# A change to a kernel

A Trainium2 kernel in raw Bass. Each change is traced through the code before it is run; then its result is given, and at the end why.

## The inputs

From the reference program:

~~~python
D_MODEL = 1024
BATCH = 1
SEQ = 512
DEPTH = 2
GRID_W = 64
CTX_LEN = 256
HEAD_DIM = 64
N_HEADS_A = 8
N_KV_A = 2
N_HEADS_B = 8
N_KV_B = 2
BRANCH_WIDTH = 512
CONV_K = 3
WINDOW = 128
Q_BLOCK = 128
N_BRANCH = 3
N_EXPERTS = 16
EXPERT_HIDDEN = 1024
CAPACITY_FACTOR = 2
ROPE_BASE = 10000.0
EPS = 1e-6
NEG_INF = -1e30
KV_A = N_KV_A * HEAD_DIM
KV_B = N_KV_B * HEAD_DIM
KV_END = 2 * KV_A + 2 * KV_B
OFF_QA = KV_END
OFF_QB = OFF_QA + N_HEADS_A * HEAD_DIM
OFF_CONV = OFF_QB + N_HEADS_B * HEAD_DIM
OFF_GATE = OFF_CONV + 3 * BRANCH_WIDTH
PROJ_WIDTH = OFF_GATE + N_BRANCH * D_MODEL
DEPTH_2 = 1
A_HEAD_DIM = 64
A_HEADS_PER_GROUP = 4
A_GROUPS = ((128, 1), (512, 4), (2048, 16))
A_HEADS = A_HEADS_PER_GROUP * len(A_GROUPS)
A_WIDTH = A_HEADS * A_HEAD_DIM
A_OUT = A_HEADS_PER_GROUP * A_HEAD_DIM
A_ROT_DIM = A_HEAD_DIM // 4
A_ROPE_THETA = 500000.0
B_HEADS = 8
B_NOPE = 64
B_ROPE = 32
B_QK = B_NOPE + B_ROPE
B_V = 64
B_Q_RANK = 512
B_KV_RANK = 256
B_ROPE_THETA = 10000.0
def setup_inputs(seed=0):
    out = dict(first_inputs(seed))
    for name, value in second_inputs(seed + 1).items():
        if name != "x":
            out[name + "_2"] = value
    return out
def setup_inputs(seed=0):
    import zlib
    import numpy as np
    out = dict(_drawn_inputs(seed))
    spreads = {}
    factors = {'g_mix': 3.532,
     'g_ffn': 4.627,
     'qg_a': 8.0,
     'kg_a': 8.0,
     'qg_b': 8.0,
     'kg_b': 8.0,
     'sink_b': 8.0,
     'b_gate_2': 64.0,
     'mla_q_norm_2': 22.68,
     'norm_mix_pre_2': 6.072,
     'mla_kv_norm_2': 8.0,
     'w_o_a_2': 3.127,
     'norm_mix_post_2': 8.0,
     'norm_mlp_pre_2': 8.0,
     'norm_mlp_post_2': 21.702}
    for name, (base, spread) in spreads.items():
        noise = np.random.default_rng([zlib.crc32(name.encode()), seed]).standard_normal(out[name].shape)
        drawn = base * np.exp(spread * noise) if base else spread * noise
        out[name] = __import__('jax').numpy.asarray(drawn.astype(out[name].dtype))
    for name, factor in factors.items():
        out[name] = (out[name] * factor).astype(out[name].dtype)
    return out
~~~

## The kernel

This version passes the check below. Parts that the changes do not touch are left out, as marked.

~~~python
from contextlib import ExitStack
import numpy as np
import concourse.bass as bass
from concourse import mybir
F32 = mybir.dt.float32
BF16 = mybir.dt.bfloat16
F32R = mybir.dt.float32r
U32 = mybir.dt.uint32
ALU = mybir.AluOpType
ACT = mybir.ActivationFunctionType
AX = mybir.AxisListType.X
D = 1024
# ... lines 13 to 15 left out
KD = 8
# ... lines 17 to 21 left out
KEPT = 3
def constants():
    f = np.float32
    p = np.arange(128)
    parts = {}
# ... lines 27 to 37 left out
    inv = (f(10000.0) ** (-np.arange(16, dtype=f) / f(16))).astype(f)
    ang = np.concatenate([(t // 64).astype(f)[:, None] * inv, (t % 64).astype(f)[:, None] * inv], 1).astype(f)
    turned = p.reshape(2, 2, 2, 16).transpose(0, 2, 1, 3).reshape(128)
    parts["cos1"], parts["sin1"] = (np.ascontiguousarray(t[turned]) for t in tables(ang, 0, 32, 64, 128))
    inv = (f(500000.0) ** (-(np.arange(8, dtype=f) * f(2.0) / f(16)))).astype(f)
    c2, s2 = tables((t.astype(f)[:, None] * inv).astype(f), 0, 8, 64, 128)
# ... lines 44 to 50 stand in the diff
    mw = near(128, -128, 256)
    i, j = p[:, None], p[None, :]
    m0 = np.concatenate([np.where(np.abs(4 * (i - j) + d) <= 64, 0.0, NEG) for d in range(3, -4, -1)], 1).astype(f)
    m1 = np.where(np.abs(i - j) <= 64, 0.0, NEG).astype(f)
    m2 = np.where((i - j) % 4 == 0, 0.0, NEG).astype(f)
# ... lines 56 to 58 left out
    at, off = {}, 0
    for n, a in parts.items():
        at[n] = (off, a.shape[1])
# ... lines 62 to 71 left out
    def up(self, stage, *name):
        self.n += 1
        assert self.settled or (stage, name) not in self.value
        self.value[stage, name] = self.n
        return self.sem, 1
    def at(self, stage, *name):
        return self.sem, self.value[stage, name] if self.settled else 1
class Banks:
    def __init__(self, tiles):
        self.tiles, self.of, self.held = tiles, {}, {}
# ... lines 82 to 84 left out
    def take(self, key, *freed):
        tile, when = self.queue.pop(0)
        self.queue.append((tile, freed))
        self.of[key] = tile
        return tile, when
    def hold(self, key, *freed):
        tile, when = self.queue.pop(0)
        self.held[key] = (tile, freed)
        self.of[key] = tile
        return tile, when
    def back(self, key):
        self.queue.append(self.held.pop(key))
class Tally:
    def then_inc(self, sem, by):
        return self
    def wait_ge(self, sem, value):
        return self
    def matmul(self, *a, **k):
        return self
    transpose = activation = tensor_tensor = scalar_tensor_tensor = tensor_scalar = matmul
    tensor_copy = tensor_reduce = reciprocal = max = match_replace = memset = dma_start = stream_shuffle = matmul
    max_index = indirect_dma_start = matmul
# ... lines 107 to 109 left out
    def wait_ge(self, sem, value):
        if self.counts.get(id(sem), 0) < value:
            self.counts[id(sem)] = value
            self.e.wait_ge(sem, value)
# ... lines 114 to 125 left out
class SeenVector(Seen):
    def __init__(self, e):
        super().__init__(e)
# ... lines 129 to 135 stand in the diff
        self.pieces, self.units, self.n, self.unit, self.plain, self.heads = [], [], 0, {}, {}, set()
    def split(self, name, cols, *pieces):
        first, size = self.n, 0
        for srcs, many in pieces:
            self.pieces.append(self.slots.add(srcs, many, "split", self.n))
# ... lines 141 to 146 left out
    def raw(self, name, srcs, many, *freed):
        self.plain[name] = len(self.pieces)
        self.pieces.append(self.slots.add(srcs, many, "plain", freed))
class Slots:
    def __init__(self, aps, sems, once=0, first=None):
        self.aps, self.sems, self.count, self.n, self.turn = aps, sems, [0] * len(sems), 0, len(aps) - once
        self.first = first or range(len(aps))
    def add(self, srcs, many, kind, what):
# ... lines 155 to 160 left out
def piece(*srcs):
    k, n, a = srcs[0].shape[0] // 128, srcs[0].shape[1], len(srcs)
    return [(lambda b, i=i: b[:, 0:k * n * a].rearrange("p (k a n) -> p k a n", k=k, a=a)[:, :, i],
             src.rearrange("(k p) n -> p k n", p=128)) for i, src in enumerate(srcs)], k * n * a
# ... lines 165 to 172 left out
def build(nc, I, cst, cmask, crope, at, out):
    ctx = ExitStack()
    with ctx:
# ... lines 176 to 181 left out
        AR = lambda a, n: arena[:, a:a + n]
# ... lines 183 to 186 left out
        tmp = sb("tmp", 5632)
        C = sb("consts", cst.shape[1])
        K = lambda n: C[:, at[n][0]:at[n][0] + at[n][1]]
        MB = sb("maskb", NMASK, BF16)
        ones = sb("ones", 128)
        PT = sb("PT", 256)
        mod = sb("mod", 2 * 96)
# ... lines 194 to 202 left out
        whole = ctx.enter_context(nc.psum_tensor("ps", [128, 4096], F32))
        bank = Banks([whole[:, 1024 * i:1024 * i + 1024] for i in range(4)])
# ... lines 205 to 215 left out
        halves = Slots([ring[:, i * 1024:(i + 1) * 1024] for i in range(2 * KEPT)], s_h)
        SIG = []
        def signals(*names):
            made = [Signal(sem(n)) for n in names]
            SIG.extend(made)
            return made
        p_pt, p_xt, p_mod, p_modt, dn, p_bo, p_n, a_hd, a_sc, a_tr, a_pv, p_br, p_rt, p_xs, e_in, e_tr, e_dn, e_cb, p_out = signals(
            "p_pt", "p_xt", "p_mod", "p_modt", "dn", "p_bo", "p_n", "a_hd", "a_sc", "a_tr", "a_pv", "p_br", "p_rt", "p_xs",
            "e_in", "e_tr", "e_dn", "e_cb", "p_out")
# ... lines 225 to 232 stand in the diff
            pass
        def dense_memory(n):
# ... lines 235 to 285 left out
        ident = K("ident")
        colA = lambda r: PT[:, r:r + 1]
        colB = lambda r: PT[:, 128 + r:129 + r]
# ... lines 289 to 295 stand in the diff
        raw2 = [tmp[:, 2304 + i * 768:3072 + i * 768] for i in range(2)]
        work = [tmp[:, i * 768:(i + 1) * 768] for i in range(5)]
        stat = [sm[:, 8 * i:8 * i + 8] for i in range(8)]
        xload = AR(R1, 6144).rearrange("p (c d) -> p c d", c=6)
        QO = AR(6144, 6144).rearrange("p (c t) -> p c t", c=8)
# ... lines 301 to 314 left out
        L_ = [AR(R2 + 768 * i, 768) for i in range(4)]
        affT = aff[:, 0:96].rearrange("p (t e) -> p t e", t=6)
        TAKE, PICK = aff[:, 96:112].bitcast(U32), aff[:, 112:144]
        BEST, FOUND, INDEX = L_[3][0:48, 0:64], L_[3][0:48, 64:128].bitcast(U32), L_[3][0:48, 128:192]
        wrv = wr[:, 0:256].rearrange("p (l k e) -> p l k e", l=2, k=8)
        def mod_source(m):
# ... lines 321 to 326 stand in the diff
                return piece(wb)
            half = wb.rearrange("(g c p) n -> g p c n", g=2, p=64)
            return [(lambda b, g=g: b[64 * g:64 * g + 64, 0:4 * n].rearrange("p (k n) -> p k n", k=4), half[g])
                    for g in (0, 1)], 4 * n
# ... lines 331 to 341 stand in the diff
            jobs += [(("r", 2 + 4 * a + c), head_halves(w_in, 512 + 512 * a + 64 * c, 256)) for a in (0, 1) for c in range(4)]
            jobs += [(("c", fp, part, f), column(w_in, 1536 + 512 * part + 256 * fp + 128 * f))
                     for fp in (0, 1) for part in (1, 2, 0) for f in (0, 1)]
            X.split(jobs[0][0], 128, jobs[0][1])
# ... lines 346 to 353 stand in the diff
                for d in range(KD):
                    t = 8 * br + d
                    if d % 2 == 0:
                        gate(t + 1)
                    if d % 2:
# ... lines 359 to 365 stand in the diff
        def expert_loads(l):
            found = []
            def add(name, src, *freed):
                srcs = [(lambda b: b, src.rearrange("(p k) n -> p (k n)", k=2)) if l else
                        (lambda b: b.rearrange("p (k n) -> p k n", k=2), src.rearrange("(k p) n -> p k n", p=128))]
# ... lines 371 to 418 left out
        def free_of(X, p):
            kind, what = X.pieces[p][3:5]
# ... lines 421 to 457 left out
        def sp_dense(e, X, before, between=None):
# ... lines 459 to 515 left out
        def pe_aside(e, X, name, what, M, kn, o, last, key, *freed):
# ... lines 517 to 522 left out
            e.wait_ge(*lo.at(X.key, X.units[u][1] - 1))
            for k in range(kn):
                e.wait_ge(*d_xl.at(X.key, what, k))
                for p, (w, h) in enumerate(((wh, m.XH), (wh, m.XL), (wl, m.XH))):
                    for n in (0, 1):
                        i = e.matmul(ps[0:M, 256 * n:256 * n + 256], w[:, k, o:o + M], h[:, 2 * k + n, 512:768],
                                     start=k == 0 and p == 0 and n == 0, stop=k == kn - 1 and p == 2, skip_group_check=True)
            if last:
                i.then_inc(*dn.up(X.key, u))
            else:
# ... lines 533 to 544 stand in the diff
            for g in range(4):
# ... lines 546 to 582 stand in the diff
                    e.wait_ge(*p_n.at(stage, k - 2))
                dst = bufs[k % 2]
# ... lines 585 to 590 left out
            e.activation(seen(dst[:, 0:T]), src, ACT.Square).then_inc(*n_sq.up(stage, k))
# ... lines 592 to 638 left out
        def act_start(e):
# ... lines 640 to 643 left out
            e.dma_start(sink[:, :], I["sink_b"].rearrange("l h -> (l h)").rearrange("(o n) -> o n", o=1).broadcast_to([128, 16])).then_inc(s_sk, 16)
            for l in (0, 1):
                e.dma_start(wrv[:, l], I["w_router"][l].rearrange("(k p) e -> p k e", p=128)).then_inc(s_r, 16)
            e.wait_ge(*d_st.at("st", "PT"))
            e.activation(sm[:, 0:16], PT[:, 128:144], ACT.Sigmoid).then_inc(*c_st.up("st", "sig"))
            for k in range(0, KD, 2):
                e.wait_ge(*p_xt.at("st", k))
                e.activation(XT[:, k, :], bank.of["xt", k][:, 0:T0], ACT.Copy).then_inc(*c_st.up("st", "xt", k))
            e.wait_ge(*c_st.at("st", "xt", 6))
            e.wait_ge(*d_st.at("st", "xt", 7))
            e.wait_ge(*d_st.at("st", "eps"))
# ... lines 655 to 661 stand in the diff
            e.memset(eps[:, :], EPS).then_inc(*d_st.up("st", "eps"))
            e.memset(cs[:, :], 0.0).then_inc(*d_st.up("st", "cs0"))
            e.memset(wr[:, 256:272], 0.0).then_inc(*d_st.up("st", "wr0"))
            e.wait_ge(*p_pt.at("st"))
            e.tensor_copy(PT[:, :], bank.of["pt"][:, 0:256]).then_inc(*d_st.up("st", "PT"))
            e.wait_ge(*c_st.at("st", "sig"))
            e.wait_ge(*d_st.at("st", "cs0"))
            e.tensor_tensor(csv[:, :, 0:2], PT[:, 128:144].rearrange("p (w k) -> p k w", w=2),
                            sm[:, 0:16].rearrange("p (w k) -> p k w", w=2), ALU.mult).then_inc(*d_st.up("st", "cs"))
            for k in range(1, KD, 2):
                e.wait_ge(*p_xt.at("st", k))
                e.tensor_copy(XT[:, k, :], bank.of["xt", k][:, 0:T0]).then_inc(*d_st.up("st", "xt", k))
            e.wait_ge(s_sk, 16)
# ... lines 675 to 681 stand in the diff
            e.wait_ge(s_rows, 16 * len(row_sources))
            e.transpose(ps[:, 0:128], rows[:, 0:128], ident)
            e.transpose(ps[:, 128:256], rows[:, 128:256], ident).then_inc(*p_pt.up("st"))
# ... lines 685 to 692 left out
            e.wait_ge(*d_st.at("st", "cs"))
# ... lines 694 to 696 left out
            for k in range(KD):
                pe_square(e, "n0", k, KD, T0, sqr[k % 2])
                for _ in range(1 + k % 2):
                    m += 1
                    pe_mod(e, m)
# ... lines 702 to 711 stand in the diff
                for w, (a, b) in enumerate(segs(T0)):
                    e.wait_ge(*d_y.at(X.key, k, w))
                    e.activation(m.XH[:, k, a:b], raw2[k % 2][:, a:b], ACT.Identity,
                                 bias=mcol(l, 0, k, w)).then_inc(*c_xh.up(X.key, "mod", k, w))
        def dve_split_mod(e, l, norm):
            m, X = MD[l], WX[l]
            def low(k):
                for w, (a, b) in enumerate(segs(T0)):
                    e.wait_ge(*c_xh.at(X.key, "mod", k, w))
                    e.scalar_tensor_tensor(out=m.XL[:, k, a:b], in0=raw2[k % 2][:, a:b], scalar=mcol(l, 0, k, w),
                                           in1=m.XHf[:, k, a:b], op0=ALU.add, op1=ALU.subtract).then_inc(*d_xl.up(X.key, "mod", k, w))
# ... lines 723 to 761 left out
        def dve_rope(e, stage, n, T, M, sin, dst, lo_, normed, swap=SWAP16):
# ... lines 763 to 770 left out
            e.wait_ge(*d_z.at(stage, n))
            if normed:
                e.tensor_tensor(y[:, 0:NX], y[:, 0:NX], z[:, 0:NX], ALU.add).then_inc(*d_s.up(stage, n))
                e.wait_ge(*d_s.at(stage, n))
                e.wait_ge(*c_ex.at(stage, n))
                e.tensor_tensor(dst, y[:, 0:T], sq[:, 0:T], ALU.mult).then_inc(*d_o.up(stage, n))
            else:
                e.tensor_tensor(dst, y[lo_:M, 0:NX], z[lo_:M, 0:NX], ALU.add).then_inc(*d_o.up(stage, n))
        def pe_proj(e, l):
# ... lines 780 to 795 stand in the diff
            for j, name in enumerate(CONV):
# ... lines 797 to 803 stand in the diff
                act_high(e, X, 0)
            act_split_mod(e, l)
            act_high(e, X, 1)
            e.wait_ge(*dn.at(X.key, X.unit["v"]))
            if l == 0:
                e.wait_ge(*d_st.at("st", "mask"))
            for n in (0, 1):
                c = min(4, 6 - 4 * n)
                src = bank.of[(X.key, "v"), n].rearrange("p (c d) -> p c d", c=4)
                e.activation(VT[:, 4 * n:4 * n + c], src[:, 0:c], ACT.Copy).then_inc(*c_ev.up(X.key, "v", n))
            gains = [colB(96 + l), colB(100 + l)] + [colB(94 + 4 * a + l) for a in (0, 1) for c in range(4)]
            for n in range(10):
                act_high(e, X, X.unit["r", n] + 1)
# ... lines 817 to 824 stand in the diff
            act_rope_norm(e, X.key, 9, rope_T(l, 9))
            T = T0 if l == 0 else NX
            for j, name in enumerate(CONV):
                _, fp, part, f = name
                u = X.unit[name]
                if j:
                    act_high(e, X, u + 1)
                if part == 1:
# ... lines 833 to 840 stand in the diff
        def dve_proj(e, l, norm):
            X = WX[l]
            if l == 0:
                dve_low(e, X, 0)
# ... lines 845 to 856 stand in the diff
            dve_rope(e, X.key, 9, rope_T(l, 9), 128, K("sin1"), dsts[9], 0, True)
            T = T0 if l == 0 else NX
            for j, name in enumerate(CONV):
                _, fp, part, f = name
# ... lines 861 to 866 left out
                if part == 2:
# ... lines 868 to 871 left out
                    e.tensor_scalar(v[:, 0:T], u[:, 0:T], cw(1), None, ALU.mult).then_inc(*d_cv.up(X.key, fp, f, "v1"))
                    e.wait_ge(*d_cv.at(X.key, fp, f, "v1"))
                    for a, b in segs(T):
                        e.scalar_tensor_tensor(out=v[:, a + 1:b], in0=u[:, a:b - 1], scalar=cw(0), in1=v[:, a + 1:b],
                                               op0=ALU.mult, op1=ALU.add).then_inc(*d_cv.up(X.key, fp, f, "v0", a))
                    for a, b in segs(T):
                        e.wait_ge(*d_cv.at(X.key, fp, f, "v0", a))
                        e.scalar_tensor_tensor(out=v[:, a:b - 1], in0=u[:, a + 1:b], scalar=cw(2), in1=v[:, a:b - 1],
                                               op0=ALU.mult, op1=ALU.add).then_inc(*d_cv.up(X.key, fp, f, "v" if b == T else "v2"))
                elif part == 0:
# ... lines 882 to 888 stand in the diff
                self.steps = [(s, g) for g, gr in enumerate(groups) for s in gr["steps"]]
# ... lines 890 to 931 left out
        def act_soft(e, A, i):
# ... lines 933 to 936 left out
            src, dst = A.units(i, A.scores(i)), A.units(i, A.P[i % 3])
# ... lines 938 to 950 left out
        def pe_turn(e, A, i, n):
            src = A.units(i, A.P[i % 3])
# ... lines 953 to 963 left out
        def act_turn(e, A, i):
# ... lines 965 to 967 left out
            dst, src = load_sides(A, i, 0)
            e.wait_ge(*a_tr.at(A.stage, i, 0))
            e.activation(dst, src, ACT.Copy).then_inc(*a_pt.up(A.stage, i))
        def dve_turn(e, A, i):
# ... lines 972 to 974 left out
            for n in range(1, A.last_load(i) + 1):
                dst, src = load_sides(A, i, n)
# ... lines 977 to 980 left out
        def pe_product(e, A, g):
            pv = A.groups[g]["pv"]
# ... lines 983 to 1053 left out
        def both_heads(PT, qs, many):
            PT = PT.rearrange("p (g c) q -> p g c q", g=2)
            return [([(g, b) for g in (0, 1) for b in (2 * n, 2 * n + 1)], PT[:, :, 2 * n:2 * n + 2, qs], 2) for n in range(many // 2)]
        def mixer_attention(l):
            groups = []
            PTB = MG.rearrange("p c t -> p (c t)").rearrange("p (b c q) -> p b c q", b=2, c=12)
            by_head = lambda PT: PT.rearrange("p (g c) q -> p g c q", g=2)
            for br in (0, 1):
                for c in range(4):
# ... lines 1063 to 1068 left out
                    for part in range(2):
                        PT = PTB[:, len(groups) % 2]
                        steps = []
                        for qb in (2 * part, 2 * part + 1):
# ... lines 1073 to 1079 left out
                            j0, o = ((0, 1), (0, 0), (2, 1), (2, 0))[qb]
# ... lines 1081 to 1096 left out
                        if br == 0:
                            turned_to = (range(6), (4, 5, 0, 1, 2, 3))
                            pv = [(x // 2, [(64 * g, val(turned_to[g][x], g), PT[:, 6 * g + x, :], 0, 256) for g in (0, 1)]) for x in range(6)]
                        else:
                            pv = [(1, [(64 * g, val((4, 5, 2 * part, 2 * part + 1)[x], g), PT[:, 6 * g + x, :], 0, 256) for g in (0, 1)]) for x in range(4)]
# ... lines 1102 to 1104 left out
                    if l == 0:
                        PT = PTB[:, len(groups) % 2]
# ... lines 1107 to 1110 left out
                        pv = [(1, [(64 * g, val(4 + x, g), PT[:, 6 * g + x, :], 0, 256) for g in (0, 1)]) for x in (0, 1)]
                        groups.append(dict(steps=[dict(U=4, stride=256, width=256, scale=0.125, sink=both, prods=prods, apart=(None, None), loads=loads)],
                                           pv=pv, out=QO[:, ch_, 512:768]))
# ... lines 1114 to 1155 left out
        def pe_merge(e, l):
            X = WX[l]
            T = T0 if l == 0 else NX
# ... lines 1159 to 1167 stand in the diff
                                pe_branch0(e, br, d, dd, d_wg.at(X.key, t - 1 + dd))
# ... lines 1169 to 1180 stand in the diff
            X = WX[l]
            T = T0 if l == 0 else NX
            for br in range(3):
# ... lines 1184 to 1190 left out
                for d in range(KD):
                    t = 8 * br + d
                    act_high(e, X, X.unit["g", br, d] + 1)
                    e.wait_ge(*dn.at(X.key, X.unit["g", br, d]))
# ... lines 1195 to 1202 stand in the diff
            for d in range(KD):
                e.wait_ge(*(l_ma.at(X.key, 16 + d)))
                e.activation(MD[l].XH[:, d, 0:T], MG[:, d, 0:T], ACT.Copy).then_inc(*c_xh.up(X.key, "out", d))
            for d in range(KD):
                act_high(e, X, X.unit["o", d] + 1)
                if d:
                    e.wait_ge(*d_xo.at(X.key, d - 1))
                    act_square(e, f"f{l}", d - 1, XT[:, d - 1, 0:T], T, sqr, tmp[:, 2304:3072])
            e.wait_ge(*d_xo.at(X.key, KD - 1))
            act_square(e, f"f{l}", KD - 1, XT[:, KD - 1, 0:T], T, sqr, tmp[:, 2304:3072])
            act_rstd(e, f"f{l}", KD, T, D)
        def dve_merge(e, l):
            X = WX[l]
            T = T0 if l == 0 else NX
            def weigh(br, d):
# ... lines 1218 to 1222 left out
                e.tensor_tensor(g if br else MG[:, d, 0:T], g, ps[:, 0:T], ALU.mult).then_inc(*d_wg.up(X.key, t))
            def low(d):
                e.wait_ge(*c_xh.at(X.key, "out", d))
                e.tensor_tensor(MD[l].XL[:, d, 0:T], MG[:, d, 0:T], MD[l].XHf[:, d, 0:T], ALU.subtract).then_inc(*d_xl.up(X.key, "out", d))
            for br in range(3):
# ... lines 1228 to 1230 left out
                    else:
                        dve_branch0(e, br, c)
# ... lines 1233 to 1240 stand in the diff
                                low(k)
# ... lines 1242 to 1252 stand in the diff
                    e.scalar_tensor_tensor(out=XT[:, d, a:b], in0=bank.of[X.key, "o", d][:, a:b], scalar=mcol(l, 2, d, w), in1=XT[:, d, a:b],
                                           op0=ALU.mult, op1=ALU.add).then_inc(*d_xo.up(X.key, *((d,) if b == T else (d, "x"))))
        def pool_merge(e, l):
            X = WX[l]
            T = T0 if l == 0 else NX
            for br in (1, 2):
                for d in range(KD):
                    t = 8 * br + d
                    e.wait_ge(*d_wg.at(X.key, t))
# ... lines 1262 to 1270 left out
        def pe_choice(e, l):
# ... lines 1272 to 1277 left out
            e.wait_ge(*d_st.at("st", "wr0"))
            for k in range(KD):
                e.wait_ge(*r_act.at(st, "h", k))
                for a, b in segs(T):
                    i = e.matmul(ps[32 * (k % 4):32 * (k % 4) + 32, a:b], wr[:, 128 * l + 16 * k:128 * l + 16 * k + 32], HT[:, k, a:b],
                                 start=k < 4, stop=k > 3, skip_group_check=True)
            i.then_inc(*p_rt.up(st, "lgp"))
            ps, when = bank.take((st, "lg"), r_dve.at(st, "af"))
            for w in when:
# ... lines 1287 to 1293 stand in the diff
                e.wait_ge(*w)
            e.wait_ge(*r_dve.at(st, "mu"))
            for a, b, cap, c0, c1 in sides:
                r = 8 * c0
                for c in range(c0, c1):
                    i = e.matmul(ps[r:r + 16, 128 * (c - c0):128 * (c - c0) + 128], affT[:, c, :], ident, start=c == c0, stop=True,
                                 skip_group_check=True)
# ... lines 1301 to 1386 left out
        def dve_choice(e, l):
# ... lines 1388 to 1422 left out
            src = E
            for r in range(8):
# ... lines 1425 to 1434 left out
                src = dst
            e.wait_ge(*r_dve.at(st, "found", 7))
            if l == 0:
                e.tensor_copy(INDEX[0:48, 0:32], FOUND[0:48, 0:32]).then_inc(*r_dve.up(st, "index", "c"))
                e.tensor_copy(INDEX[0:16, 32:64], FOUND[0:16, 32:64]).then_inc(*r_dve.up(st, "index"))
            else:
                e.tensor_copy(INDEX[0:16, :], FOUND[0:16, :]).then_inc(*r_dve.up(st, "index"))
# ... lines 1442 to 1444 left out
                e.tensor_copy(TAKE[0:64, :], ps[0:64, 0:16]).then_inc(*r_dve.up(st, "take", "x"))
                e.tensor_scalar(TAKE[64:96, :], ps[64:96, 512:528], float(NX), None, ALU.add).then_inc(*r_dve.up(st, "take"))
                e.tensor_copy(PICK[:, 16:32], ps[:, 528:544]).then_inc(*r_dve.up(st, "pick", "c"))
            else:
                e.tensor_copy(TAKE[:, 0:8], ps[:, 16:24]).then_inc(*r_dve.up(st, "take"))
            e.tensor_copy(PICK[:, 0:16], ps[:, 16:32]).then_inc(*r_dve.up(st, "pick"))
        MANY = NE // 2
        DONE = [("in", 0), ("in", 1)] + [x for p in range(1, MANY) for x in (("in", 2 * p), ("dn", p - 1), ("in", 2 * p + 1))] + [("dn", MANY - 1)]
# ... lines 1453 to 1462 left out
        def slot_of(l, name):
            s, arrived = arrival[l][name]
            return ES[l].aps[s].rearrange("p (k n) -> p k n", k=2), arrived
        def emptied(e, l, n):
            if n < 0:
                return
            kind, x = DONE[n]
# ... lines 1470 to 1563 left out
        def pe_inner(e, l, x):
# ... lines 1565 to 1570 left out
            for k2 in range(4):
                for w in (0, 1):
                    W, arrived = slot_of(l, ("in", x, k2, w))
# ... lines 1574 to 1597 left out
        def pe_outer(e, l, p):
# ... lines 1599 to 1604 left out
            for f2 in range(4):
                W, arrived = zip(*[slot_of(l, ("dn", p, f2, x)) for x in (0, 1)])
# ... lines 1607 to 1781 left out
        KH, QH, VH = ch(2048, 8), ch(6144, 8), AR(Z + 10240, 2048).rearrange("p (c d) -> p c d", c=4)
# ... lines 1783 to 1806 left out
        def dilated_attention():
            groups = []
            PTD = AR(Z + 11264, 6144).rearrange("p (b c q) -> p b c q", b=2, c=12)
            for c in (0, 1):
                val = lambda g, j, h: VD[:, j, 256 * g + 64 * (2 * c + h):256 * g + 64 * (2 * c + h) + 64]
                for part in (0, 1):
                    PT = PTD[:, len(groups) % 2]
# ... lines 1814 to 1825 left out
                    pv = [(1 + j // 2, [(64 * h, val(0, j, h), PT[:, 8 * h + j, :], 0, 256) for h in (0, 1)]) for j in range(4)]
# ... lines 1827 to 1830 left out
        def latent_attention():
            groups = []
            PTM = tmp[:, 0:4096].rearrange("p (b c q) -> p b c q", b=2, c=8)
            for hp in range(4):
                for part in (0, 1):
                    PT = PTM[:, len(groups) % 2]
# ... lines 1837 to 1842 left out
                    pv = [(j // 2, [(64 * g, VH[:, j, 64 * (2 * hp + g):64 * (2 * hp + g) + 64], PT[:, 4 * g + j, :], 0, 256) for g in (0, 1)])
# ... lines 1844 to 1849 left out
        def pe_second(e):
# ... lines 1851 to 1911 left out
            def back(k, c):
                e.wait_ge(*(l_an if k % 2 else d_an).at("no", "x", k))
                i = e.transpose(bank.of["back", c][:, k * 128:(k + 1) * 128], X_(k)[:, c], ident)
                if k == KD - 1:
                    i.then_inc(*p_out.up("back", c))
# ... lines 1917 to 1927 left out
            for f in range(32):
# ... lines 1929 to 1931 left out
                for c in range(4):
# ... lines 1933 to 1937 left out
                    for p, (h, w) in enumerate(((x2.XH, wh), (x2.XH, wl), (x2.XL, wh))):
                        for n in (0, 512):
                            i = e.matmul(ps[:, n:n + 512], ff_part(h, f)[c], w[:, 0, n:n + 512], start=f == 0 and p == 0, stop=f == 31 and p == 2,
                                         skip_group_check=True)
# ... lines 1942 to 2149 left out
                e.tensor_copy(BACK[c], quarters(bank.of["back", c])).then_inc(*d_out.up("fin", "back", c))
# ... lines 2151 to 2311 left out
    arrays, aps = {}, {}
# ... lines 2313 to 2315 left out
        aps[name] = nc.dram_tensor("in_" + name, a.shape, F32, kind="ExternalInput").ap()
    c, at, masks, rope = constants()
# ... lines 2318 to 2325 left out
~~~

## The check

Each version is built for the chip and then run in the instruction-level simulator with its race detector on. The run must end, and the outputs must be finite and agree with the reference within bounds. A version can fail by a data race, a semaphore race, a deadlock, NaN or inf, wrong values, a read of memory that it has not written, or a refusal by the build. The simulator fills memory that was never written with NaN and refuses most reads of bytes that still belong to an earlier tile.

## Change 1, to the kernel above

~~~diff
--- before.py
+++ after.py
@@ -44,7 +44,7 @@
     inv = (f(10000.0) ** (-(np.arange(16, dtype=f) * f(2.0) / f(32)))).astype(f)
     c3, s3 = tables((t.astype(f)[:, None] * inv).astype(f), 64, 16, 96, 96)
     parts["iota"] = np.broadcast_to(np.arange(NX, dtype=f)[None], (128, NX))
-    parts["fold"] = (p[:, None] % 32 == np.arange(16)[None, :]).astype(f)
+    parts["fold"] = (p[:, None] % 32 == np.arange(32)[None, :]).astype(f)
     k = np.arange(-512, 512)[None, :]
     q = p[:, None]
     near = lambda r, a, b: np.where(np.abs(q - k[:, a + 512:b + 512]) <= r, 0.0, NEG).astype(f)
@@ -129,7 +129,7 @@
         self.tensor_tensor, self.scalar_tensor_tensor, self.tensor_scalar = e.tensor_tensor, e.scalar_tensor_tensor, e.tensor_scalar
         self.tensor_copy, self.tensor_reduce, self.reciprocal = e.tensor_copy, e.tensor_reduce, e.reciprocal
         self.max, self.match_replace, self.memset, self.stream_shuffle = e.max, e.match_replace, e.memset, e.stream_shuffle
-        self.max_index = e.max_index
+        self.max_index, self.transpose = e.max_index, e.transpose
 class Weights:
     def __init__(self, key, slots):
         self.key, self.slots = key, slots
@@ -225,8 +225,8 @@
         c_st, c_mod, hi, c_xh, c_ev, c_sq, c_ln, c_ex, n_sq, n_ln, n_rs, a_ex, a_pt, a_rb, g_sg, r_act, c_xs, e_si, e_y, c_out = signals(
             "c_st", "c_mod", "hi", "c_xh", "c_ev", "c_sq", "c_ln", "c_ex", "n_sq", "n_ln", "n_rs", "a_ex", "a_pt", "a_rb", "g_sg",
             "r_act", "c_xs", "e_si", "e_y", "c_out")
-        d_st, d_mod, lo, d_y, d_xl, d_sw, d_z, d_s, d_o, d_cv, a_rm, a_ng, a_su, a_rc, a_tl, a_ov, d_wg, d_xo, r_dve, e_hb, e_ht, e_st, d_lz, d_ff, d_an, d_out = signals(
-            "d_st", "d_mod", "lo", "d_y", "d_xl", "d_sw", "d_z", "d_s", "d_o", "d_cv", "a_rm", "a_ng", "a_su", "a_rc", "a_tl", "a_ov",
+        d_st, d_mod, d_md, lo, d_y, d_xl, d_sw, d_z, d_s, d_o, d_cv, a_rm, a_ng, a_su, a_rc, a_tl, a_ov, d_wg, d_xo, r_dve, e_hb, e_ht, e_st, d_lz, d_ff, d_an, d_out = signals(
+            "d_st", "d_mod", "d_md", "lo", "d_y", "d_xl", "d_sw", "d_z", "d_s", "d_o", "d_cv", "a_rm", "a_ng", "a_su", "a_rc", "a_tl", "a_ov",
             "d_wg", "d_xo", "r_dve", "e_hb", "e_ht", "e_st", "d_lz", "d_ff", "d_an", "d_out")
         l_rc, l_na, l_ma, l_an = signals("l_rc", "l_na", "l_ma", "l_an")
         class Mem:
@@ -289,7 +289,11 @@
         csv = cs[:, :].rearrange("p (k w) -> p k w", w=32)
         modv = mod[:, :].rearrange("p (l j w) -> p l j w", l=2, w=2)
         A1v = A1[:, :].rearrange("p (l m k w) -> p l m k w", l=2, m=2, w=2)
-        MR = tmp[:, 3840:4352]
+        MR0 = TR = tmp[:, 3840:4352]
+        ACC = [tmp[:, 4352 + 512 * i:4864 + 512 * i] for i in (0, 1)]
+        RS = tmp[:, 5376:5632].rearrange("p (s q w b) -> p s q w b", s=2, q=4, w=2)
+        MODS = [(pair, q) for pair in range(1, 6) for q in range(4)]
+        vectors = lambda g: (0, 1) if MODS[g][0] < 4 else (0,)
         mcol = lambda l, which, k, w: modv[:, l, 8 * which + k, w:w + 1]
         sqr = [tmp[:, i * 768:(i + 1) * 768] for i in range(2)]
         rst = tmp[:, 1536:2304]
@@ -321,6 +325,17 @@
             l, n2, nb, k = m // 48, m // 16 % 3, m // 8 % 2, m % 8
             o = 2048 * n2 + 1024 * nb
             return [(lambda b: b, I["w_ada"][l][128 * k:128 * k + 128, o:o + 1024])], 1024
+        def mod_quarter(g, c):
+            pair, q = MODS[g]
+            o = 2048 * (pair % 3) + 512 * q
+            return piece(I["w_ada"][pair // 3][256 * c:256 * c + 256, o:o + 512])
+        def mods_beside_conv(j):
+            return [(j // 4, j % 4)] if j < 8 else []
+        def mods_beside_gate(l, t):
+            i = t // 2
+            return [((2, 12)[l] + i, 2 * (t % 2) + c) for c in (0, 1)] if i < (10, 8)[l] else []
+        def folds_beside_gate(l, t):
+            return [MODS[g][0] for g in ((2, 12)[l] + t // 2 - 2,) if t % 2 == 0 and 0 <= t // 2 - 2 < (10, 8)[l] and MODS[g][1] == 3]
         def branch(l, br, d, n):
             wb = I["w_branch"][l][br][:, 128 * d:128 * d + n]
             if br == 2:
@@ -331,11 +346,11 @@
         def mixer_weights(l):
             X = Weights(f"x{l}", halves)
             w_in = I["w_in"][l]
-            def mods(*tiles):
-                if l == 0:
-                    for m in tiles:
-                        X.raw(("mod", m), *mod_source(m), p_mod, "mod", m)
-            mods(*range(16))
+            for m in range(16) if l == 0 else ():
+                X.raw(("mod", m), *mod_source(m), p_mod, "mod", m)
+            def mods(parts):
+                for g, c in parts:
+                    X.raw(("mods", g, c), *mod_quarter(g, c), d_md, "mod", g, 2 * c + 1, vectors(g)[-1])
             X.split("v", 256, *[piece(*[w_in[512 * q:512 * q + 512, 256 * a + 128:256 * a + 256] for a in (0, 1)])
                                 for q in (0, 1)])
             jobs = [((("r", a)), head_halves(w_in, 256 * a, 64)) for a in (0, 1)]
@@ -346,8 +361,8 @@
             for j in range(len(jobs)):
                 if j + 1 < len(jobs):
                     X.split(jobs[j + 1][0], 128, jobs[j + 1][1])
-                if j < 16:
-                    mods(16 + 2 * j, 17 + 2 * j)
+                if l == 0 and j > 9:
+                    mods(mods_beside_conv(j - 10))
             gate = lambda t: X.split(("g", t // 8, t % 8), 128, column(w_in, 3072 + 128 * t))
             gate(0)
             for br in range(3):
@@ -359,7 +374,7 @@
                         X.split(("b", br, d), 256, branch(l, br, d - 1, 256))
                         if t < 23:
                             gate(t + 1)
-                    mods(48 + 2 * t, 49 + 2 * t)
+                    mods(mods_beside_gate(l, t))
             for d in range(KD):
                 X.split(("o", d), 128, column(I["w_out"][l], 128 * d))
             return X
@@ -533,12 +548,12 @@
                 i.then_inc(*p_br.up(X.key, "aside", name, o))
         def pe_mod(e, m):
             X = WX[0]
-            pair, nb, k = m // 16, m // 8 % 2, m % 8
-            if m % 16 == 0:
-                ps, when = bank.hold(("mod", pair), c_mod.at("mod", pair))
+            nb, k = m // 8, m % 8
+            if m == 0:
+                ps, when = bank.hold("mod", c_mod.at("mod"))
                 for w in when:
                     e.wait_ge(*w)
-            ps = bank.of["mod", pair]
+            ps = bank.of["mod"]
             p = X.plain["mod", m]
             e.wait_ge(*X.pieces[p][5])
             w = halves.aps[X.pieces[p][0]]
@@ -546,37 +561,80 @@
                 i = e.matmul(ps[32 * g:32 * g + 32, 256 * nb:256 * nb + 256], csv[:, k, :], w[:, 256 * g:256 * g + 256],
                              start=k == 0, stop=k == 7)
             i.then_inc(*p_mod.up("mod", m))
-            if m % 16 == 15:
-                bank.back(("mod", pair))
-        def act_mod(e, pair):
-            e.wait_ge(*p_mod.at("mod", 16 * pair + 15))
-            if pair:
-                e.wait_ge(*p_modt.at("mod", pair - 1))
-            e.activation(MR, bank.of["mod", pair][:, 0:512], ACT.Copy).then_inc(*c_mod.up("mod", pair))
-        def pe_modt(e, pair):
+            if m == 15:
+                bank.back("mod")
+        def act_mod(e):
+            e.wait_ge(*p_mod.at("mod", 15))
+            e.activation(MR0, bank.of["mod"][:, 0:512], ACT.Copy).then_inc(*c_mod.up("mod"))
+        def pe_modt(e):
+            ps, when = bank.take("modt", d_mod.at("mod", 0, 1))
+            for w in when:
+                e.wait_ge(*w)
+            e.wait_ge(*c_mod.at("mod"))
+            for c in range(4):
+                i = e.transpose(ps[:, 128 * c:128 * c + 128], MR0[:, 128 * c:128 * c + 128], ident)
+            i.then_inc(*p_modt.up("mod", 0))
+        def dve_mod(e):
+            e.wait_ge(*p_modt.at("mod", 0))
+            pv = bank.of["modt"][:, 0:512].rearrange("p (n h g w) -> p n g h w", n=2, h=2, g=4)
+            for nb in (0, 1):
+                o = modv[:, 0, 8 * nb:8 * nb + 8, :].rearrange("p (g h) w -> p g h w", h=2)
+                b = PT[:, 32 + 8 * nb:40 + 8 * nb].rearrange("p (g h) -> p g h", h=2)
+                e.tensor_tensor(o, pv[:, nb, :, :, 0:2], b.unsqueeze(3).broadcast_to([128, 4, 2, 2]),
+                                ALU.add).then_inc(*d_mod.up("mod", 0, nb))
+            dve_gain(e, 0)
+        def dve_gain(e, pair):
+            l, m = pair // 3, pair % 3 // 2
+            g = PT[:, 16 * m + 8 * l:16 * m + 8 * l + 8].unsqueeze(2).broadcast_to([128, 8, 2])
+            e.wait_ge(*d_mod.at("mod", pair, 1))
+            e.scalar_tensor_tensor(out=A1v[:, l, m], in0=modv[:, l, 24 * m + 8:24 * m + 16, :], scalar=1.0, in1=g,
+                                   op0=ALU.add, op1=ALU.mult).then_inc(*d_mod.up("mod", pair, "A"))
+        def dve_mod_part(e, X, g, c):
+            s, srcs, many, kind, what, arrived = X.pieces[X.plain["mods", g, c]]
+            e.wait_ge(*arrived)
+            for k in (2 * c, 2 * c + 1):
+                src = halves.aps[s][:, 512 * (k % 2):512 * (k % 2) + 512]
+                for w in vectors(g):
+                    if k == 0:
+                        if g:
+                            e.wait_ge(*d_md.at("turn", g - 1, w if w in vectors(g - 1) else 0))
+                        e.tensor_scalar(ACC[w], src, csv[:, 0, w:w + 1], None, ALU.mult).then_inc(*d_md.up("mod", g, k, w))
+                        continue
+                    e.wait_ge(*d_md.at("mod", g, k - 1, w))
+                    e.scalar_tensor_tensor(out=ACC[w], in0=src, scalar=csv[:, k, w:w + 1], in1=ACC[w], op0=ALU.mult,
+                                           op1=ALU.add).then_inc(*d_md.up("mod", g, k, w))
+            if c < 3:
+                return
+            pair, q = MODS[g]
+            if q == 0 and pair > 2:
+                e.wait_ge(*p_modt.at("mod", pair - 2))
+            for w in vectors(g):
+                e.wait_ge(*d_md.at("mod", g, KD - 1, w))
+                e.transpose(TR, ACC[w]).then_inc(*d_md.up("turn", g, w))
+                e.wait_ge(*d_md.at("turn", g, w))
+                e.tensor_reduce(RS[:, pair % 2, q, w], TR.rearrange("p (b i) -> p b i", i=32), AX, ALU.add).then_inc(*d_md.up("sum", g, w))
+        def pe_fold(e, pair):
             ps, when = bank.take(("modt", pair), d_mod.at("mod", pair, 1))
             for w in when:
                 e.wait_ge(*w)
-            e.wait_ge(*c_mod.at("mod", pair))
-            for c in range(4):
-                i = e.transpose(ps[:, 128 * c:128 * c + 128], MR[:, 128 * c:128 * c + 128], ident)
-            i.then_inc(*p_modt.up("mod", pair))
-        def dve_mod(e, pair):
+            g = MODS.index((pair, 3))
+            many = len(vectors(g))
+            e.wait_ge(*d_md.at("sum", g, many - 1))
+            e.matmul(ps[:, 0:64 * many].rearrange("p (q w b) -> p q w b", q=4, w=many), K("fold").unsqueeze(1).broadcast_to([128, 4, 32]),
+                     RS[:, pair % 2, :, 0:many], start=True, stop=True).then_inc(*p_modt.up("mod", pair))
+        def dve_fold(e, pair):
             l, n2 = pair // 3, pair % 3
+            many = len(vectors(MODS.index((pair, 3))))
             e.wait_ge(*p_modt.at("mod", pair))
-            pv = bank.of["modt", pair][:, 0:512].rearrange("p (n h g w) -> p n g h w", n=2, h=2, g=4)
-            for nb in (0, 1):
-                j0 = 16 * n2 + 8 * nb
-                o = modv[:, l, j0:j0 + 8, :].rearrange("p (g h) w -> p g h w", h=2)
-                b = PT[:, 32 + 48 * l + j0:40 + 48 * l + j0].rearrange("p (g h) -> p g h", h=2)
-                e.tensor_tensor(o, pv[:, nb, :, :, 0:2], b.unsqueeze(3).broadcast_to([128, 4, 2, 2]),
-                                ALU.add).then_inc(*d_mod.up("mod", pair, nb))
+            ps = bank.of["modt", pair][:, 0:64 * many].rearrange("p (q w k g) -> p g q k w", q=4, w=many, k=4)
+            for g in range(4):
+                r = slice(32 * g, 32 * g + 32)
+                o = modv[r, l, 16 * n2:16 * n2 + 16, 0:many].rearrange("p (q k) w -> p q k w", q=4)
+                b = PT[r, 32 + 48 * l + 16 * n2:48 + 48 * l + 16 * n2].rearrange("p (q k) -> p q k", q=4)
+                e.tensor_tensor(o, ps[r, g], b.unsqueeze(3).broadcast_to([32, 4, 4, many]),
+                                ALU.add).then_inc(*d_mod.up("mod", pair, 1 if g == 3 else ("part", g)))
             if n2 != 1:
-                m = n2 // 2
-                g = PT[:, 16 * m + 8 * l:16 * m + 8 * l + 8].unsqueeze(2).broadcast_to([128, 8, 2])
-                e.wait_ge(*d_mod.at("mod", pair, 1))
-                e.scalar_tensor_tensor(out=A1v[:, l, m], in0=modv[:, l, 24 * m + 8:24 * m + 16, :], scalar=1.0, in1=g,
-                                       op0=ALU.add, op1=ALU.mult).then_inc(*d_mod.up("mod", pair, "A"))
+                dve_gain(e, pair)
         def act_square(e, stage, k, src, T, bufs, total=None, seen=lambda t: t):
             if total is None:
                 if k > 1:
@@ -655,7 +713,7 @@
             for k in range(KD):
                 act_square(e, "n0", k, XT[:, k, :], T0, sqr)
             act_rstd(e, "n0", KD, T0, D)
-            act_mod(e, 0)
+            act_mod(e)
         def dve_start(e):
             e.memset(rows, 0.0).then_inc(*d_st.up("st", "zero"))
             e.memset(ones[:, :], 1.0).then_inc(*d_st.up("st", "ones"))
@@ -675,7 +733,7 @@
             e.tensor_scalar(less[:, :], sink[:, :], -1.0, None, ALU.mult).then_inc(*d_st.up("st", "less"))
             e.wait_ge(s_m, 16)
             e.tensor_copy(MB[:, :], AR(R2, NMASK)).then_inc(*d_st.up("st", "mask"))
-            dve_mod(e, 0)
+            dve_mod(e)
         def pe_start(e):
             ps, _ = bank.take("pt", d_st.at("st", "PT"))
             e.wait_ge(s_c, 16)
@@ -702,10 +760,9 @@
             while m < 15:
                 m += 1
                 pe_mod(e, m)
-            pe_modt(e, 0)
+            pe_modt(e)
         ROPED = [("r", n) for n in range(10)]
         CONV = [("c", fp, part, f) for fp in (0, 1) for part in (1, 2, 0) for f in (0, 1)]
-        pair_at = {7: 1, 15: 2}
         def act_split_mod(e, l):
             m, X = MD[l], WX[l]
             for k in range(KD):
@@ -780,16 +837,8 @@
             X = WX[l]
             pe_values3(e, X, "v", 6, lambda k: d_xl.at(X.key, "mod", k, 1), (X.key, "v"),
                        c_ev.at(X.key, "v", 0), c_ev.at(X.key, "v", 1))
-            def mods(j):
-                if l == 0:
-                    if j - 1 in pair_at:
-                        pe_modt(e, pair_at[j - 1])
-                    if j < 16:
-                        pe_mod(e, 16 + 2 * j)
-                        pe_mod(e, 17 + 2 * j)
             for n in range(10):
                 pe_linear3(e, X, ("r", n), 128, rope_T(l, n), (X.key, "r", n), c_sq.at(X.key, n))
-                mods(n)
                 if n:
                     pe_head_sums(e, X.key, n - 1, rope_T(l, n - 1))
             pe_head_sums(e, X.key, 9, rope_T(l, 9))
@@ -797,7 +846,6 @@
                 _, fp, part, f = name
                 freed = (c_ev.at(X.key, "u", fp, f), d_cv.at(X.key, fp, f, "u"), d_cv.at(X.key, fp, f, "o"))[(1, 2, 0).index(part)]
                 pe_linear3(e, X, name, 128, T0 if l == 0 else NX, (X.key,) + name, freed)
-                mods(10 + j)
         def act_proj(e, l):
             X = WX[l]
             if l == 0:
@@ -817,8 +865,6 @@
                 if n == 0:
                     e.wait_ge(*d_xl.at(X.key, "mod", KD - 1, 1))
                 act_rope_in(e, X.key, n, rope_T(l, n), 128, gains[n], dn.at(X.key, X.unit["r", n]), True)
-                if l == 0 and n in pair_at:
-                    act_mod(e, pair_at[n])
                 if n:
                     act_rope_norm(e, X.key, n - 1, rope_T(l, n - 1))
             act_high(e, X, X.unit[CONV[0]] + 1)
@@ -833,8 +879,6 @@
                     e.wait_ge(*dn.at(X.key, u))
                     e.wait_ge(*(d_cv.at(X.key, 0, f, "v") if fp else d_o.at(X.key, 8 + f)))
                     e.activation(work[f][:, 0:T], bank.of[(X.key,) + name][:, 0:T], ACT.Copy).then_inc(*c_ev.up(X.key, "u", fp, f))
-                if l == 0 and 10 + j in pair_at:
-                    act_mod(e, pair_at[10 + j])
         def pool_proj(e, l):
             for n in range(10):
                 pool_rope(e, WX[l].key, n, 128, K("cos1"))
@@ -845,12 +889,8 @@
             dve_split_mod(e, l, norm)
             dve_low(e, X, 1)
             dsts = [KT[:, a, :] for a in (0, 1)] + [QO[:, c, 0:rope_T(l, 2)] for c in range(8)]
-            def mods(j):
-                if l == 0 and j - 1 in pair_at:
-                    dve_mod(e, pair_at[j - 1])
             for n in range(10):
                 dve_low(e, X, X.unit["r", n] + 1)
-                mods(n)
                 if n:
                     dve_rope(e, X.key, n - 1, rope_T(l, n - 1), 128, K("sin1"), dsts[n - 1], 0, True)
             dve_low(e, X, X.unit[CONV[0]] + 1)
@@ -882,7 +922,8 @@
                     e.wait_ge(*dn.at(X.key, X.unit[name]))
                     e.wait_ge(*d_cv.at(X.key, fp, f, "v"))
                     e.tensor_tensor(OC[:, c, 0:T], v[:, 0:T], ps[:, 0:T], ALU.mult).then_inc(*d_cv.up(X.key, fp, f, "o"))
-                mods(10 + j)
+                for g, part_ in mods_beside_conv(j) if l == 0 else ():
+                    dve_mod_part(e, X, g, part_)
         class Att:
             def __init__(self, stage, groups, P, PT):
                 self.stage, self.groups, self.P, self.PT = stage, groups, P, PT
@@ -1159,9 +1200,9 @@
             for br in range(3):
                 for d in range(KD):
                     t = 8 * br + d
-                    if l == 0 and t in (8, 16):
-                        pe_modt(e, 2 + t // 8)
                     pe_linear3(e, X, ("g", br, d), 128, T, (X.key, "g", t), g_sg.at(X.key, t))
+                    for pair in folds_beside_gate(l, t):
+                        pe_fold(e, pair)
                     if d % 2:
                         for dd in (0, 1):
                             if l == 0:
@@ -1169,12 +1210,7 @@
                                 continue
                             pe_aside(e, X, ("b", br, d), br, 128, 4, 128 * dd, dd, (X.key, "b", br, d - 1 + dd),
                                      d_wg.at(X.key, t - 1 + dd))
-                    if l == 0:
-                        pe_mod(e, 48 + 2 * t)
-                        pe_mod(e, 49 + 2 * t)
             for d in range(KD):
-                if l == 0 and d == 2:
-                    pe_modt(e, 5)
                 pe_linear3(e, X, ("o", d), 128, T, (X.key, "o", d), d_xo.at(X.key, d), low=(lambda k: d_xl.at(X.key, "out", k)) if d == 0 else None)
             pe_total(e, f"f{l}", KD, T, tmp[:, 2304:3072], sqr[0])
         def act_merge(e, l):
@@ -1195,8 +1231,6 @@
                     if t > 4:
                         e.wait_ge(*(d_wg.at(X.key, t - 5) if t < 13 else l_ma.at(X.key, t - 5)))
                     e.activation(work[t % 5][:, 0:T], bank.of[X.key, "g", t][:, 0:T], ACT.Sigmoid).then_inc(*g_sg.up(X.key, t))
-                    if l == 0 and t % 8 == 7:
-                        act_mod(e, 3 + t // 8)
                     if d % 2:
                         act_high(e, X, X.unit["b", br, d] + 1)
             e.wait_ge(*dn.at(X.key, X.unit["g", 2, 7]))
@@ -1233,8 +1267,8 @@
                 for d in range(KD):
                     t = 8 * br + d
                     dve_low(e, X, X.unit["g", br, d] + 1)
-                    if l == 0 and t in (8, 16):
-                        dve_mod(e, 2 + t // 8)
+                    for pair in folds_beside_gate(l, t - 1):
+                        dve_fold(e, pair)
                     if d % 2:
                         if br == 2 and d == 7:
                             for k in range(6):
@@ -1242,11 +1276,11 @@
                         weigh(br, d - 1)
                         dve_low(e, X, X.unit["b", br, d] + 1)
                         weigh(br, d)
+                    for g, part in mods_beside_gate(l, t):
+                        dve_mod_part(e, X, g, part)
             low(6)
             low(7)
             for d in range(KD):
-                if l == 0 and d == 2:
-                    dve_mod(e, 5)
                 dve_low(e, X, X.unit["o", d] + 1)
                 e.wait_ge(*dn.at(X.key, X.unit["o", d]))
                 for w, (a, b) in enumerate(segs(T)):
@@ -1287,7 +1321,7 @@
                 e.wait_ge(*w)
             e.wait_ge(*r_act.at(st, "lgp"))
             for c in range(ntc):
-                i = e.matmul(ps[:, 16 * c:16 * c + 16], L_[1][:, 128 * c:128 * c + 128], K("fold"), start=c == 0, stop=True, skip_group_check=True)
+                i = e.matmul(ps[:, 16 * c:16 * c + 16], L_[1][:, 128 * c:128 * c + 128], K("fold")[:, 0:16], start=c == 0, stop=True, skip_group_check=True)
             i.then_inc(*p_rt.up(st, "lg"))
             ps, when = bank.take((st, "E"), r_dve.at(st, "E"))
             for w in when:
~~~

### Trace

1. Hunks in order.
- `fold` becomes [128,32], adding 16 constant columns.
- `SeenVector` exposes `transpose`. A signal `d_md` is added.
- `MR` becomes `MR0 = TR = tmp[:, 3840:4352]`. `ACC` takes 4352:5376 and `RS` takes 5376:5632, all inside `tmp`. `MODS` holds 20 (pair, quarter) entries, and `vectors(g)` gives the columns to compute.
- `mod_quarter`, `mods_beside_conv`, `mods_beside_gate` and `folds_beside_gate` form the schedule. `mixer_weights` streams the new pieces through `halves`.
- `pe_mod`, `act_mod`, `pe_modt` and `dve_mod` now serve pair 0 only. `dve_gain`, `dve_mod_part`, `pe_fold` and `dve_fold` are new.
- The start, projection and merge functions swap the old calls for the new ones. The router matmul slices `K("fold")[:, 0:16]`.

2. Is the schedule complete? `MODS[g]` is pair 1 for g 0..3, pair 2 for 4..7, pair 3 for 8..11, pair 4 for 12..15 and pair 5 for 16..19. The conv loop at j = 0..7 gives g = 0,1 with c = 0..3. Layer 0 gates t = 0..19 give g = 2..11, two parts per t. Layer 1 gates t = 0..15 give g = 12..19. Each (g, c) is loaded once and used once.

3. Do the folds follow their sums? In layer 0 the index is t//2, so folds fall at t = 6 (g=3), 14 (g=7) and 22 (g=11). The parts of g=3 are issued at t = 2,3, and those of g=11 at t = 18,19. In layer 1 the index is 10 + t//2, giving t = 10 (g=15) and t = 18 (g=19, issued at t = 14,15). `dve_fold` runs one t later. Pair 1 is ready before `mcol(0, 2, ...)`, pair 3 before layer 1, and pair 4 before the layer 1 "o" loop. The order holds.

4. Is the weight layout right? `mod_quarter` passes 256 rows by 512 columns, so `piece` has k=2, n=512 and fills 1024 columns, one slot. Half k%2 holds rows 128k to 128k+127 for k = 2c, 2c+1. That matches `csv[:, k, w:w + 1]`, a [128,1] scalar. The slot is freed at `d_md` ("mod", g, 2c+1, last vector), the final read of it. The body of `free_of` is left out, but the argument tuple has the form of the old `p_mod, "mod", m`.

5. Is the reduction right? The Trainium skill's VectorE page says the DVE transpose works in 32×32 blocks. So `TR[32G+r, 32b+i]` = `ACC[32G+i, 32b+r]`, and the reduce over i leaves in `RS[32G+r, b]` the sum over quadrant G of column 32b+r. The fold matmul, with M = 4·32 = 128, sums over G and repeats the result in every quadrant. `dve_fold` splits b into (k g), and partition 32g+r takes column 512q+128k+32g+r, which is chunk j = 4q+k. The bias slice `PT[r, 32+48l+16n2 : ...]` matches. The values are right for the w that are computed.

6. Buffer order. `ACC[w]` at k=0 waits for the previous "turn"; later k wait for k-1. `RS` at q=0 with pair > 2 waits for `p_modt` of pair-2, its last reader on the PE. `TR` is first written long after `dve_mod` has waited for `p_modt` of pair 0, so `MR0` has been read. Could the transpose for w=1 overwrite `TR` while the w=0 reduce reads it? No wait on "sum" stands between them. Both are on the Vector engine, and its page says that the next op does not start until the pipe empties, by which time the reduce has consumed its input. That makes a failure there unlikely. Whether attention uses `tmp` above 4352, where `RS` for g=0,1 must survive, is left out.

7. Banks. `pe_fold` takes a tile after gate 6, then gate 7, b 6 and b 7 follow: b 7 lands on gate 6's tile, freed by its sigmoid. The fold's tile is freed by `dve_fold` at t=7, which needs only `p_modt`. No cycle appears. The fold output is at most 128 fp32 columns, inside one bank.

8. Who writes every byte of `mod` that is read? `vectors = lambda g: (0, 1) if MODS[g][0] < 4 else (0,)`, so pairs 4 and 5 have `many` = 1. `dve_fold` writes `modv[r, l, 16 * n2:16 * n2 + 16, 0:many]`: for pair 5 (l=1, n2=2) that is `modv[:, 1, 32:48, 0:1]`. Column w=1 of chunks 32..47 gets no write from it, while the old `dve_mod` wrote both columns with `[128, 4, 2, 2]`.

9. Does anything read that column? For pair 5, n2 = 2, so `if n2 != 1: dve_gain(e, pair)` runs. There l = 1, m = 1, and the input is `modv[:, l, 24 * m + 8:24 * m + 16, :]` = `modv[:, 1, 32:40, :]`, with both w, against `g` broadcast to [128, 8, 2]. So 8 unwritten words per partition are read. Pair 4 has n2 = 1 and no gain; pair 3 has both columns.

10. Could an earlier write cover them? `mod = sb("mod", 2 * 96)` is its own tensor. The printed `dve_start` clears `rows`, `ones`, `eps`, `cs` and `wr`, but not `mod`. `dve_mod` writes l=0 chunks 0..15 only. Pairs 1 to 3 write l=0 chunks 16..47 and l=1 chunks 0..15. No printed line writes l=1, chunks 32..39, w=1. The old code had no need of a clear, since every pair was written in full.

11. Consequence. At layer 1, t = 19, the `scalar_tensor_tensor` in `dve_gain` reads memory that still holds the NaN fill. Layer 1 after merging works on T = `NX`, with w=0 only, so the w=1 column probably never reaches an output. The read itself still occurs on every schedule.

12. Weighing. The unwritten read in steps 8 to 11 is certain on every schedule, unless a line left out clears `mod`. The `TR` reuse and the hidden use of `tmp` are only possible faults. The forecast is a failure through a read of never-written SBUF in `dve_gain(e, 5)`; the nearest alternative is that it is reported as NaN on the way.

Verdict before the run: it reads memory that it has not written, or goes out of bounds (chance of passing: 8 in 100).

### Result

The version was refused by the build.

~~~text
AssertionError: matmul: the stationary operand (lhsT) lowers to [[1824, 128], [0, 4], [1, 32]], which must be a [K, M] pattern with exactly one free dimension (got 3 dims including the partition dim); slice or rearrange lhsT so its free dims merge (the compiler back end: "RHS AP can only have one free dimension")
  line 2325, in _: pe_program(SeenTensor(e))
  line 2236, in pe_program: pe_merge(e, l)
  line 1205, in pe_merge: pe_fold(e, pair)
  line 623, in pe_fold: e.matmul(ps[:, 0:64 * many].rearrange("p (q w b) -> p q w b", q=4, w=many), K("fold").unsqueeze(1).broadcast_to([128, 4, 32]),
~~~

## Why change 1 failed

Another version passed the same check. Against the failing version:

~~~diff
--- before.py
+++ after.py
@@ -583,11 +583,11 @@
                 e.tensor_tensor(o, pv[:, nb, :, :, 0:2], b.unsqueeze(3).broadcast_to([128, 4, 2, 2]),
                                 ALU.add).then_inc(*d_mod.up("mod", 0, nb))
             dve_gain(e, 0)
-        def dve_gain(e, pair):
+        def dve_gain(e, pair, many=2):
             l, m = pair // 3, pair % 3 // 2
-            g = PT[:, 16 * m + 8 * l:16 * m + 8 * l + 8].unsqueeze(2).broadcast_to([128, 8, 2])
+            g = PT[:, 16 * m + 8 * l:16 * m + 8 * l + 8].unsqueeze(2).broadcast_to([128, 8, many])
             e.wait_ge(*d_mod.at("mod", pair, 1))
-            e.scalar_tensor_tensor(out=A1v[:, l, m], in0=modv[:, l, 24 * m + 8:24 * m + 16, :], scalar=1.0, in1=g,
+            e.scalar_tensor_tensor(out=A1v[:, l, m, :, 0:many], in0=modv[:, l, 24 * m + 8:24 * m + 16, 0:many], scalar=1.0, in1=g,
                                    op0=ALU.add, op1=ALU.mult).then_inc(*d_mod.up("mod", pair, "A"))
         def dve_mod_part(e, X, g, c):
             s, srcs, many, kind, what, arrived = X.pieces[X.plain["mods", g, c]]
@@ -610,6 +610,8 @@
                 e.wait_ge(*p_modt.at("mod", pair - 2))
             for w in vectors(g):
                 e.wait_ge(*d_md.at("mod", g, KD - 1, w))
+                if w or g:
+                    e.wait_ge(*(d_md.at("sum", g, 0) if w else d_md.at("sum", g - 1, vectors(g - 1)[-1])))
                 e.transpose(TR, ACC[w]).then_inc(*d_md.up("turn", g, w))
                 e.wait_ge(*d_md.at("turn", g, w))
                 e.tensor_reduce(RS[:, pair % 2, q, w], TR.rearrange("p (b i) -> p b i", i=32), AX, ALU.add).then_inc(*d_md.up("sum", g, w))
@@ -620,21 +622,21 @@
             g = MODS.index((pair, 3))
             many = len(vectors(g))
             e.wait_ge(*d_md.at("sum", g, many - 1))
-            e.matmul(ps[:, 0:64 * many].rearrange("p (q w b) -> p q w b", q=4, w=many), K("fold").unsqueeze(1).broadcast_to([128, 4, 32]),
-                     RS[:, pair % 2, :, 0:many], start=True, stop=True).then_inc(*p_modt.up("mod", pair))
+            sums = RS[:, pair % 2, :, 0:many].rearrange("p q w (k g) -> p g q w k", g=4)
+            for g in range(4):
+                i = e.matmul(ps[32 * g:32 * g + 32, 0:16 * many].rearrange("p (q w k) -> p q w k", q=4, w=many), K("fold"), sums[:, g],
+                             start=True, stop=True)
+            i.then_inc(*p_modt.up("mod", pair))
         def dve_fold(e, pair):
             l, n2 = pair // 3, pair % 3
             many = len(vectors(MODS.index((pair, 3))))
             e.wait_ge(*p_modt.at("mod", pair))
-            ps = bank.of["modt", pair][:, 0:64 * many].rearrange("p (q w k g) -> p g q k w", q=4, w=many, k=4)
-            for g in range(4):
-                r = slice(32 * g, 32 * g + 32)
-                o = modv[r, l, 16 * n2:16 * n2 + 16, 0:many].rearrange("p (q k) w -> p q k w", q=4)
-                b = PT[r, 32 + 48 * l + 16 * n2:48 + 48 * l + 16 * n2].rearrange("p (q k) -> p q k", q=4)
-                e.tensor_tensor(o, ps[r, g], b.unsqueeze(3).broadcast_to([32, 4, 4, many]),
-                                ALU.add).then_inc(*d_mod.up("mod", pair, 1 if g == 3 else ("part", g)))
+            ps = bank.of["modt", pair][:, 0:16 * many].rearrange("p (q w k) -> p q k w", q=4, w=many)
+            o = modv[:, l, 16 * n2:16 * n2 + 16, 0:many].rearrange("p (q k) w -> p q k w", q=4)
+            b = PT[:, 32 + 48 * l + 16 * n2:48 + 48 * l + 16 * n2].rearrange("p (q k) -> p q k", q=4)
+            e.tensor_tensor(o, ps, b.unsqueeze(3).broadcast_to([128, 4, 4, many]), ALU.add).then_inc(*d_mod.up("mod", pair, 1))
             if n2 != 1:
-                dve_gain(e, pair)
+                dve_gain(e, pair, many)
         def act_square(e, stage, k, src, T, bufs, total=None, seen=lambda t: t):
             if total is None:
                 if k > 1:
~~~

`pe_fold` passes `K("fold").unsqueeze(1).broadcast_to([128, 4, 32])` as the stationary operand. `K("fold")` is a [128, 32] slice of the constants. The broadcast adds a dimension of step 0 and count 4 in front of the 32 columns of step 1, which gives the printed pattern `[[1824, 128], [0, 4], [1, 32]]`. A step of 0 over 4 copies cannot merge with a run of 32 at step 1, so two free dimensions remain, and the builder asserts while it emits the matmul. That is likely the first `pe_fold`, pair 1 at t = 6 of layer 0; the message does not name it.

The deciding rule is the message's: `lhsT` must be "a [K, M] pattern with exactly one free dimension". The Trainium skill's TensorE page gives the stationary operand's size but not this rule.

Hunk 3 cures it. Each of four matmuls takes plain `K("fold")`, with M = 32, and writes `ps[32 * g:32 * g + 32, ...]`. The choice of quadrant moves to the moving operand: `sums[:, g]` picks the sums b = 4k + g. Partition 32g + r thus still receives column 128k + 32g + r of each quarter, so the result is the intended one, and `dve_fold` needs a single add over 128 partitions.

On a chip. The build refuses this version, so no program exists and nothing reaches a chip.

The trace in hindsight. Step 5 went wrong. It said "The fold matmul, with M = 4·32 = 128, sums over G and repeats the result in every quadrant", which checks the arithmetic and assumes that this broadcast, with its repeat in front of 32 columns, may be a stationary operand. The printed code shows the step-0 dimension, and stationary operands of other printed matmuls, such as `csv[:, k, :]` and `w[:, k, o:o + M]`, are plain column slices.

Steps 8 to 11 name a real second hazard in the printed code, which this run never reached. The passing version lacks it: hunk 1 limits `dve_gain` to `0:many`. Step 12 was wrong to call that read certain on every schedule and to forecast it as the failure, since the builder stops earlier.

Step 6 dismissed the reuse of `TR` too lightly. It took the pipeline drain as an order between the reduce and the next transpose, but the VectorE page says that a next op that is not held starts earlier. Hunk 2 adds waits on "sum" there; whether the checker would have objected was not run.

To carry over. When a change gives a matmul a broadcast or rearranged stationary operand, write out its step and count pairs and check that the free dimensions merge into one; a step-0 repeat in front of a longer run does not.
